# A change to a kernel

A Trainium2 kernel in Tile. Each change is traced through the code before it is run; then its result is given, and at the end why.

## The inputs

From the reference program:

~~~python
D_MODEL = 1024
BATCH = 1
SEQ = 1024
DEPTH = 1
MIX_WIDTH = D_MODEL
A_HEADS = 4
A_DV = MIX_WIDTH // 2 // A_HEADS
A_DK = A_DV // 2
B_HEADS = 4
B_DV = MIX_WIDTH // 2 // B_HEADS
B_DK = B_DV // 2
A_QK = A_HEADS * A_DK
A_V = A_HEADS * A_DV
B_QK = B_HEADS * B_DK
B_V = B_HEADS * B_DV
GLA_RANK = 16
GLA_GATE_TEMP = 16.0
CONV_W = 3
D_FF = 2816
CHUNK = 64
EPS = 1e-6
IN_WIDTHS = (2 * A_QK, A_V, A_V, 4 * A_HEADS, B_QK, B_QK, B_V, B_V, 2 * GLA_RANK)
IN_COLS = 2 * A_QK + A_V + A_V + 4 * A_HEADS + B_QK + B_QK + B_V + B_V + 2 * GLA_RANK
kernel_name = "hybrid_mlstm_gla_convffn_encoder"
_drawn_inputs = setup_inputs
def setup_inputs(seed: int = 0) -> dict:
    key = jax.random.key(seed)
    ks = jax.random.split(key, 20)
    f32 = jnp.float32
    def nrm(k, shape, scale):
        return jax.random.normal(k, shape, f32) * scale
    def gain(k, shape):
        return 1.0 + 0.05 * jax.random.normal(k, shape, f32)
    f_base = jnp.linspace(3.0, 6.0, A_HEADS, dtype=f32)
    i_base = jnp.zeros((A_HEADS,), f32)
    gate_base = jnp.concatenate([i_base, f_base, i_base, f_base])
    return {
        "x": nrm(ks[0], (BATCH, SEQ, D_MODEL), 1.0),
        "norm_mix_pre": gain(ks[1], (DEPTH, D_MODEL)),
        "norm_mix_post": gain(ks[2], (DEPTH, D_MODEL)),
        "norm_ffn_pre": gain(ks[3], (DEPTH, D_MODEL)),
        "norm_ffn_post": gain(ks[4], (DEPTH, D_MODEL)),
        "w_in": nrm(ks[5], (DEPTH, D_MODEL, IN_COLS), D_MODEL ** -0.5),
        "mlstm_gate_b": gate_base + nrm(ks[6], (DEPTH, 4 * A_HEADS), 0.1),
        "mlstm_conv_w": nrm(ks[7], (DEPTH, CONV_W, 2 * A_QK), CONV_W ** -0.5),
        "mlstm_conv_b": nrm(ks[8], (DEPTH, 2 * A_QK), 0.02),
        "mlstm_norm": gain(ks[9], (DEPTH, A_HEADS, A_DV)),
        "gla_w2": nrm(ks[10], (DEPTH, 2, GLA_RANK, B_QK), GLA_RANK ** -0.5),
        "gla_b": nrm(ks[11], (DEPTH, 2, B_QK), 0.02),
        "gla_norm": gain(ks[12], (DEPTH, B_HEADS, B_DV)),
        "w_out": nrm(ks[13], (DEPTH, MIX_WIDTH, D_MODEL), MIX_WIDTH ** -0.5),
        "ffn_w_gate": nrm(ks[14], (DEPTH, D_MODEL, D_FF), D_MODEL ** -0.5),
        "ffn_w_up": nrm(ks[15], (DEPTH, D_MODEL, D_FF), D_MODEL ** -0.5),
        "ffn_conv_w": nrm(ks[16], (DEPTH, CONV_W, D_FF), CONV_W ** -0.5),
        "ffn_conv_b": nrm(ks[17], (DEPTH, D_FF), 0.02),
        "ffn_w_down": nrm(ks[18], (DEPTH, D_FF, D_MODEL), D_FF ** -0.5),
    }
def setup_inputs(seed=0):
    import zlib
    import numpy as np
    out = dict(_drawn_inputs(seed))
    spreads = {}
    factors = {'mlstm_conv_b': 3.319, 'gla_b': 8.0, 'ffn_conv_b': 4.861}
    for name, (base, spread) in spreads.items():
        noise = np.random.default_rng([zlib.crc32(name.encode()), seed]).standard_normal(out[name].shape)
        drawn = base * np.exp(spread * noise) if base else spread * noise
        out[name] = __import__('jax').numpy.asarray(drawn.astype(out[name].dtype))
    for name, factor in factors.items():
        out[name] = (out[name] * factor).astype(out[name].dtype)
    return out
~~~

## The kernel

This version passes the check below. Parts that the changes do not touch are left out, as marked.

~~~python
from contextlib import ExitStack
import numpy as np
import concourse.bass as bass
import concourse.tile as tile
from concourse import mybir
from concourse._compat import with_exitstack
F32 = mybir.dt.float32
F32R = mybir.dt.float32r
U32 = mybir.dt.uint32
AF = mybir.ActivationFunctionType
ALU = mybir.AluOpType
AX = mybir.AxisListType
PSUM = bass.MemoryType.PSUM
P = 128
T = 1024
D = 1024
NK = D // P
NT = T // P
NC = T // P
H = 4
DK = 64
DV = 128
DFF = 2816
WA = 6
RD = 7
NF = DFF // P
EPS = 1e-6
TEMP = 16.0
BIG = 1e30
W_AUX, W_GLA, W_ML, W_OUT = 0.8, 0.25, 0.2, 0.5
C_AQK, C_AV, C_AO, C_AG = 0, 512, 1024, 1536
C_BQ, C_BK, C_BV, C_BR, C_LR = 1552, 1808, 2064, 2576, 3088
def _interleave(*gens):
    live = [[g, w, 0.0] for g, w in gens]
    while live:
        e = min(live, key=lambda v: v[2])
        e[2] += e[1]
        try:
            w = next(e[0])
            if w is not None:
                e[1] = w
        except StopIteration:
            live.remove(e)
@with_exitstack
def tile_encoder_layer(
    ctx: ExitStack,
    tc: tile.TileContext,
    a: dict,
    out: bass.AP,
    scratch=None,
):
    nc = tc.nc
    scratch = scratch or (lambda name, shape: tc.dram_tile(shape, F32, name=name))
    x = a["x"].rearrange("b s d -> (b s) d")
    y_out = out.rearrange("b s d -> (b s) d")
    w_in = a["w_in"][0].rearrange("(k p) n -> p k n", p=P)
    w_out = a["w_out"][0].rearrange("(k p) n -> p k n", p=P)
    w_gate = a["ffn_w_gate"][0].rearrange("(k p) n -> p k n", p=P)
    w_up = a["ffn_w_up"][0].rearrange("(k p) n -> p k n", p=P)
    w_down = a["ffn_w_down"][0].rearrange("(k p) n -> p k n", p=P)
    dqq = scratch("dqq", [NC, DK, H, P])
    dkk = scratch("dkk", [NC, DK, H, P])
    dmqq = scratch("dmqq", [NC, DK, H, P])
    dmk = scratch("dmk", [NC, DK, H, P])
    dS = [scratch(f"dS{c}", [P, H, P + 1]) for c in range(NC)]
    dvb = [scratch(f"dvb{i}", [512, 512]) for i in range(2)]
    dva = [scratch(f"dva{i}", [512, 512]) for i in range(2)]
    dG = [scratch(f"dG{i}", [512, D]) for i in range(2)]
    dyb = [scratch(f"dyb{c}", [P, 512]) for c in range(NC)]
    dya = [scratch(f"dya{c}", [P, 512]) for c in range(NC)]
    drr = [scratch(f"drr{i}", [NC, H, P]) for i in range(2)]
    dri = [scratch(f"dri{i}", [NC, H, P]) for i in range(2)]
    ddec = [scratch(f"ddec{i}", [H, NC]) for i in range(2)]
    dA = [scratch(f"dA{p}", [P, 7, 512]) for p in range(NF // 2)]
    dx2 = [scratch(f"dx2_{t}", [P, D]) for t in range(NT)]
    nc.scalar.preload_act_table_set("natural_log_exp_and_others")
    cst = ctx.enter_context(tc.tile_pool(name="cst", bufs=1))
    ps_ctx = ExitStack()
    mm = ps_ctx.enter_context(tc.tile_pool(name="mm", bufs=3, space=PSUM))
    pe = ps_ctx.enter_context(tc.tile_pool(name="pe", bufs=2, space=PSUM))
    ps = ps_ctx.enter_context(tc.tile_pool(name="ps", bufs=3, space=PSUM))
    ident = cst.tile([P, P], F32, name="ident")
    nc.sync.dma_start(ident, a["cin"][:, 0:128])
    one = cst.tile([P, 1], F32, name="one")
    nc.gpsimd.memset(one, 1.0)
    hg = cst.tile([P, NK, 1], F32, name="hg")
    nc.sync.dma_start(hg[:, 0:4, :], a["mlstm_norm"][0].rearrange("h (d o) -> d h o", o=1))
    nc.sync.dma_start(hg[:, 4:8, :], a["gla_norm"][0].rearrange("h (d o) -> d h o", o=1))
    nc.vector.tensor_scalar(out=hg, in0=hg, scalar1=0.5, scalar2=None, op0=ALU.mult)
    rs2 = cst.tile([P, NT], F32, name="rs2")
    mhalf = cst.tile([P, 8], F32, name="mhalf")
    nc.gpsimd.memset(mhalf, -0.5)
    def split_scaled(hi, lo, src, g):
        nc.scalar.activation(hi, src, AF.Copy, scale=g)
        nc.vector.scalar_tensor_tensor(out=lo, in0=src, scalar=g, in1=hi.bitcast(F32), op0=ALU.mult, op1=ALU.subtract)
    def split(hi, lo, src):
        nc.scalar.copy(out=hi, in_=src)
        nc.vector.tensor_tensor(out=lo, in0=src, in1=hi.bitcast(F32), op=ALU.subtract)
    def rows_of(vec, n=D):
        return vec.rearrange("(o n) -> o n", o=1).broadcast_to([P, n])
    def rsqrt_mean(pool, ss, n, width):
        v = pool.tile([P, width], F32, name="rs_v")
        nc.vector.tensor_scalar(out=v, in0=ss, scalar1=1.0 / n, scalar2=EPS, op0=ALU.mult, op1=ALU.add)
        r = pool.tile([P, width], F32, name="rs_r")
        nc.gpsimd.tensor_tensor(out=r, in0=v, in1=mhalf[:, 0:width], op=ALU.pow)
        return r
    right = ExitStack()
    xt = right.enter_context(tc.tile_pool(name="xt", bufs=1, side="right"))
    wp = right.enter_context(tc.tile_pool(name="wp", bufs=2, side="right"))
    xh = xt.tile([P, NK, T], F32R, name="xh")
    xl = xt.tile([P, NK, T], F32R, name="xl")
    def transpose_split(src, dh, dl, t):
        for g in range(2):
            pt = ps.tile([P, 4, P], F32, name="pt", tag="ps")
            for j in range(4):
                kk = 4 * g + j
                nc.tensor.transpose(pt[:, j, :], src[:, kk * P:(kk + 1) * P], ident)
            split(dh[:, 4 * g:4 * g + 4, t * P:(t + 1) * P], dl[:, 4 * g:4 * g + 4, t * P:(t + 1) * P], pt)
    def wprep(src, segs):
        n = sum(s[1] for s in segs)
        wh = wp.tile([P, NK, 256], F32R, name="wh")
        wl = wp.tile([P, NK, 256], F32R, name="wl")
        for g in range(4):
            raw = wp.tile([P, 2, 256], F32, name="wraw", bufs=3)
            o = 0
            for c0, w in segs:
                nc.sync.dma_start(raw[:, :, o:o + w], src[:, 2 * g:2 * g + 2, c0:c0 + w])
                o += w
            split(wh[:, 2 * g:2 * g + 2, 0:n], wl[:, 2 * g:2 * g + 2, 0:n], raw[:, :, 0:n])
        return wh, wl
    rst = right.enter_context(tc.tile_pool(name="rst", bufs=1, side="right"))
    stg = right.enter_context(tc.tile_pool(name="stg", bufs=2, side="right"))
    mid_ctx = ExitStack()
    mid = mid_ctx.enter_context(tc.tile_pool(name="mid", bufs=1))
    cin = mid.tile([P, 416], F32, name="cin")
    nc.sync.dma_start(cin, a["cin"][:, 128:544])
    cap = [cin[:, 160:288], cin[:, 288:416]]
    bmask = mid.tile([P, 5, 32], U32, name="bmask")
    nc.vector.tensor_copy(bmask, cin[:, 0:160].rearrange("p (m t) -> p m t", t=32))
    def f_block(wh, wl, j, hf):
        acc = mm.tile([P, 512], F32, name="facc", tag="mm")
        cs = slice(j * P, (j + 1) * P)
        hs = slice(hf * 512, (hf + 1) * 512)
        for k in range(NK):
            for n, (w, v) in enumerate(((wh, xh), (wh, xl), (wl, xh))):
                nc.tensor.matmul(acc, w[:, k, cs], v[:, k, hs], start=(k == 0 and n == 0), stop=(k == NK - 1 and n == 2))
        return acc
    def t_block(wh, wl, q):
        acc = mm.tile([P, 2, 256], F32, name="tacc", tag="mm")
        for i in range(2):
            ts = slice((2 * q + i) * P, (2 * q + i + 1) * P)
            for k in range(NK):
                for n, (v, w) in enumerate(((xh, wh), (xh, wl), (xl, wh))):
                    nc.tensor.matmul(acc[:, i, :], v[:, k, ts], w[:, k, :], start=(k == 0 and n == 0), stop=(k == NK - 1 and n == 2))
        return acc
    cols = mid.tile([P, NC, 3, 36], F32, name="cols")
    cw = rst.tile([P, 4, 3], F32, name="cw")
    cb = rst.tile([P, 4, 1], F32, name="cb")
    def load_consts():
        for i in range(4):
            nc.sync.dma_start(cw[:, i, :], a["mlstm_conv_w"][0, :, i * P:(i + 1) * P].rearrange("w p -> p w"))
            nc.sync.dma_start(cb[:, i, :], a["mlstm_conv_b"][0, i * P:(i + 1) * P].rearrange("(p o) -> p o", o=1))
        nc.vector.tensor_scalar(out=cw, in0=cw, scalar1=0.5, scalar2=None, op0=ALU.mult)
        nc.vector.tensor_scalar(out=cb, in0=cb, scalar1=0.5, scalar2=None, op0=ALU.mult)
    dec = mid.tile([P, H, NC], F32, name="dec")
    R = 36
    NS = 304
    sml = rst.tile([P, NT, 48], F32, name="sml")
    s1c = ExitStack()
    s1 = s1c.enter_context(tc.tile_pool(name="s1", bufs=2))
    wh0 = s1.tile([P, NK, NS], F32R, name="wh0", bufs=1)
    wl0 = s1.tile([P, NK, NS], F32R, name="wl0", bufs=1)
    gpre = s1.tile([P, D], F32, name="gpre", bufs=1)
    xins = {}
    def fetch_x(t):
        xins[t] = s1.tile([P, D], F32, name="xin", bufs=3)
        nc.sync.dma_start(xins[t], x[t * P:(t + 1) * P, :])
    def load_x(t):
        if t not in xins:
            fetch_x(t)
        xt_ = xins[t]
        xs = s1.tile([P, D], F32, name="xs")
        ss = s1.tile([P, 1], F32, name="ss")
        nc.scalar.activation(xs, xt_, AF.Square, accum_out=ss)
        r = rsqrt_mean(s1, ss, D, 1)
        nc.vector.scalar_tensor_tensor(out=xs, in0=xt_, scalar=r, in1=gpre, op0=ALU.mult, op1=ALU.mult)
        transpose_split(xs, xh, xl, t)
    fetch_x(0)
# ... lines 189 to 191 left out
    for g in range(4):
        raw = s1.tile([P, 2, NS], F32, name="wraw0", bufs=2)
# ... lines 194 to 199 left out
    for t in range(NT):
# ... lines 201 to 203 left out
        acc = mm.tile([P, NS], F32, name="vacc", tag="mm")
# ... lines 205 to 207 left out
        if t % 4 == 0:
            vst = stg.tile([P, 4, 256], F32, name="stg")
# ... lines 210 to 215 left out
    rw = rctx.enter_context(tc.tile_pool(name="rw", bufs=1))
    lrx = rw.tile([33, T], F32, name="lrx")
    gst = rw.tile([48, T], F32, name="gst")
    w2b = rw.tile([33, H, P], F32, name="w2b")
    gmask = rw.tile([P, H, P + 1], F32, name="gmask")
    gb = rw.tile([R, 2], F32, name="gb")
    accs = [mm.tile([P, 512], F32, name="sacc", tag="mm") for _ in range(2)]
# ... lines 223 to 234 left out
    def gate_rows():
        gi = rw.tile([R, NC, P], F32, name="gi")
        gf = rw.tile([R, NC, P], F32, name="gf")
# ... lines 238 to 251 left out
        lt = rw.tile([R, NC, P], F32, name="lt")
# ... lines 253 to 256 left out
        rmask = rw.tile([R, NC, P], F32, name="rmask")
# ... lines 258 to 260 left out
        rb = rw.tile([R, NC, P], F32, name="rb")
        rm = rw.tile([R, NC, P], F32, name="rm")
        nc.gpsimd.memset(rb, 0.0)
        nc.gpsimd.memset(rm, 0.0)
        for i in range(2):
            rs = slice(32 * i, 32 * i + 4)
            v = (lambda z: flat(z)[rs, :]) if i == 0 else (lambda z: flat(z)[rs, :][:, ::-1])
            nc.vector.tensor_tensor_scan(v(rb), v(rmask), v(gf), 0.0, ALU.mult, ALU.add)
            nc.vector.tensor_tensor_scan(v(rm), v(gf), v(gi), 0.0, ALU.add, ALU.max)
        yield
        sm = rw.tile([R, 4, NC], F32, name="sm")
        nc.gpsimd.memset(sm, 0.0)
        for i in range(2):
            rs = slice(32 * i, 32 * i + 4)
            e = P - 1 if i == 0 else 0
            nc.vector.tensor_copy(sm[rs, 0, :], rb[rs, :, e])
            nc.vector.tensor_copy(sm[rs, 1, :], rm[rs, :, e])
# ... lines 278 to 281 left out
        dcr = rw.tile([R, NC], F32, name="dcr")
# ... lines 283 to 299 left out
        for c in range(NC):
            pt = ps.tile([P, 3, 36], F32, name="ptc", tag="ps")
# ... lines 302 to 304 left out
    def gla_decay():
        for c in range(NC):
            z = ps.tile([P, H, P], F32, name="z", tag="ps")
            for h in range(H):
                nc.tensor.matmul(z[:, h, :], w2b[:, h, :], lrx[:, c * P:(c + 1) * P], start=True, stop=True)
            e = rw.tile([P, H, P], F32, name="dD", bufs=2)
# ... lines 311 to 313 left out
            A = rw.tile([P, H, P + 1], F32, name="dA", bufs=2)
# ... lines 315 to 322 left out
    def heads(dst, j):
        return dst[:, :, 2 * j:2 * j + 2, :].rearrange("c d h t -> h d c t")
    def put(dst, s, j):
        v = s.rearrange("p (c t) -> p c t", t=P)
        for i in range(2):
            nc.sync.dma_start(heads(dst, j)[i], v[64 * i:64 * i + 64])
    def in_bqk(c0, dst, scale):
        wh, wl = wprep(w_in, ((c0, 256),))
        yield
        for j in range(2):
            s = stg.tile([P, T], F32, name="stg")
            for hf in range(2):
                acc = f_block(wh, wl, j, hf)
                nc.scalar.mul(out=s[:, hf * 512:(hf + 1) * 512], in_=acc, mul=scale)
                yield
            put(dst, s, j)
    def in_v(c0, dst, gs=(0, 1)):
        for g in gs:
            wh, wl = wprep(w_in, ((c0 + 256 * g, 256),))
            yield
            for q in range(4):
                if q % 2 == 0:
                    s = stg.tile([P, 4, 256], F32, name="stg")
                acc = t_block(wh, wl, q)
                nc.scalar.copy(out=s[:, 2 * (q % 2):2 * (q % 2) + 2, :], in_=acc)
                if q % 2:
                    nc.sync.dma_start(dst[q // 2].rearrange("(t p) n -> p t n", p=P)[:, :, 256 * g:256 * g + 256], s)
                yield
    def in_aqk():
        for g in range(2):
            wh, wl = wprep(w_in, ((C_AQK + 256 * g, 256),))
            yield
            for j in range(2):
                i = 2 * g + j
                s = stg.tile([P, T], F32, name="stg")
                edge = stg.tile([P, 1], F32, name="edge")
                for hf in range(2):
# ... lines 360 to 364 left out
                    if hf == 0:
                        nc.vector.tensor_copy(edge, acc[:, 511:512])
                    else:
                        nc.vector.scalar_tensor_tensor(out=s[:, 512:513], in0=edge, scalar=cw[:, i, 0:1], in1=s[:, 512:513], op0=ALU.mult, op1=ALU.add)
                        nc.vector.scalar_tensor_tensor(out=s[:, 511:512], in0=acc[:, 0:1], scalar=cw[:, i, 2:3], in1=s[:, 511:512], op0=ALU.mult, op1=ALU.add)
                    yield
                for hf in range(2):
                    th = pe.tile([P, 512], F32, name="th", tag="pe")
                    v = s[:, hf * 512:(hf + 1) * 512]
                    nc.scalar.activation(th, v, AF.Tanh)
                    nc.vector.scalar_tensor_tensor(out=v, in0=th, scalar=1.0, in1=v, op0=ALU.add, op1=ALU.mult)
                put(dmqq if g == 0 else dmk, s, j)
        done["aqk"] = True
    def in_gate(c0, off, silu):
        for g in range(2):
            wh, wl = wprep(w_in, ((c0 + 256 * g, 256),))
            yield
            for q in range(4):
                if q % 2 == 0:
                    s = stg.tile([P, 4, 256], F32, name="stg")
# ... lines 385 to 392 left out
    def chain(*gs):
        for g in gs:
            yield from g
    done = {"y": 0}
    mctx = ExitStack()
    def mix():
# ... lines 399 to 404 left out
        gp = mctx.enter_context(tc.tile_pool(name="gp", bufs=2, reuse_waits="tile"))
        mslots = gp.tile([P, NC, H, P + 1], F32, name="mslots", bufs=1)
        def slot_edges(s):
            nc.gpsimd.memset(s[0:64, 0], 0.0)
            nc.gpsimd.memset(s[64:128, NC - 1], 0.0)
        slot_edges(mslots)
        def v_tile(pool, src, c):
            v = pool.tile([P, H, P + 1], F32, name="v")
            nc.sync.dma_start(v[:, :, 0:P], src[c // 4][(c % 4) * P:(c % 4 + 1) * P, :].rearrange("t (h e) -> t h e", e=P))
            return v
        def load(pool, name, src, bufs=2):
            t = pool.tile([P, H, P], F32, name=name, bufs=bufs)
            for i in range(2):
                nc.sync.dma_start(t[64 * i:64 * i + 64], src)
            return t
        def state_out(sl, c, parts):
            for h0, n, u in parts:
                if c < NC - 1:
                    nc.scalar.copy(out=sl[0:64, c + 1, h0:h0 + n, :], in_=u[0:64])
                if c > 0:
                    nc.scalar.copy(out=sl[64:128, c - 1, h0:h0 + n, :], in_=u[64:128])
        def state_step(sl, sc, c, d):
            o = c + 1 if d == 0 else c - 1
            rs = slice(64 * d, 64 * d + 64)
            for h in range(H):
                nc.vector.scalar_tensor_tensor(out=sl[rs, o, h, :], in0=sl[rs, c, h, :], scalar=sc(c, h)[rs], in1=sl[rs, o, h, :], op0=ALU.mult, op1=ALU.add)
        def head_norm(pool, o, dst):
            sq = pool.tile([P, P], F32, name="sq")
            ss = pool.tile([P, H], F32, name="ss")
            for h in range(H):
                nc.scalar.activation(sq, o[:, h, :], AF.Square, accum_out=ss[:, h:h + 1])
            r = rsqrt_mean(pool, ss, DV, H)
            yv = pool.tile([P, H, P], F32, name="yv")
            nc.vector.tensor_tensor(out=yv, in0=o, in1=r.rearrange("p (h o) -> p h o", o=1).broadcast_to([P, H, P]), op=ALU.mult)
            nc.sync.dma_start(dst, yv.rearrange("p h e -> p (h e)"))
        def gla():
            lctx = ExitStack()
            lp = lctx.enter_context(tc.tile_pool(name="lp", bufs=2, reuse_waits="tile"))
            w2k = lambda name, bufs=2: lp.tile([P, H, P], F32, name=name, bufs=bufs)
            slots = lp.tile([P, NC, H, P], F32, name="slots", bufs=1)
            slot_edges(slots)
            kz = {hh: lp.tile([P, H, P], F32, name=f"kz{hh}", bufs=1) for hh in (16, 8, 4, 2, 1)}
            for z in kz.values():
                nc.gpsimd.memset(z, 0.0)
            gam = lp.tile([P, NC, H], F32, name="gam", bufs=1)
            bc = lambda z, n: z.broadcast_to([n, H, P])
            live = {}
            def edge_decay(S, rows_x, rows_d):
                X, tot = S[:, :, 0:P], S[:, :, P:P + 1]
                Dt = w2k("D")
                nc.gpsimd.tensor_tensor(out=Dt[rows_d], in0=X[rows_d], in1=bc(tot[rows_d], 64), op=ALU.subtract)
                E = pe.tile([P, H, P], F32, name="E", tag="pe")
                nc.scalar.activation(E[rows_x], X[rows_x], AF.Exp, scale=1.0 / TEMP)
                nc.scalar.activation(E[rows_d], Dt[rows_d], AF.Exp, scale=-1.0 / TEMP)
                return E
            lo, hi = slice(0, 64), slice(64, 128)
            def states():
                for c in range(NC):
                    S = lp.tile([P, H, P + 1], F32, name="S")
# ... lines 464 to 467 left out
                    E = edge_decay(S, hi, lo)
# ... lines 469 to 471 left out
                    pt = ps.tile([P, H, P], F32, name="ptk", tag="ps")
                    for h in range(H):
                        nc.tensor.transpose(pt[:, h, :], kd[:, h, :], ident)
                    KT = w2k("KT", 1)
                    nc.scalar.copy(out=KT, in_=pt)
                    U = ps.tile([P, H, P], F32, name="U", tag="ps")
# ... lines 478 to 486 left out
            def levels(c):
                S = lp.tile([P, H, P + 1], F32, name="S")
# ... lines 489 to 495 left out
                X = S[:, :, 0:P]
                Pt = w2k("Pt")
                acc = lp.tile([P, H, 32], F32, name="acc")
                mi = 0
                for L in (64, 32, 16, 8, 4, 2, 1):
# ... lines 501 to 505 left out
                    E = pe.tile([P, H, P], F32, name="E", tag="pe")
# ... lines 507 to 509 left out
                    Q = w2k("Q")
                    if L == 64:
                        nc.vector.tensor_tensor(out=Q, in0=E, in1=z64, op=ALU.mult)
                    elif L == 32:
                        nc.vector.tensor_tensor(out=Q, in0=E, in1=qq, op=ALU.mult)
                        K = w2k("K", 1)
                        nc.vector.tensor_tensor(out=K, in0=E, in1=kk, op=ALU.mult)
                    else:
                        nc.vector.tensor_tensor(out=Q, in0=E, in1=qq, op=ALU.mult)
                        K = kz[L]
# ... lines 520 to 522 left out
                    if L == 64:
                        sc = ps.tile([P, H, 64], F32, name="sc", tag="ps")
# ... lines 525 to 529 left out
                    else:
                        sc = ps.tile([P, H, 32], F32, name="sc", tag="ps")
                        for h in range(H):
                            for b in range(4):
                                bs = slice(32 * b, 32 * b + 32)
                                if L == 32:
                                    ob = slice(32 * (b ^ 1), 32 * (b ^ 1) + 32)
                                    rs = lo if b % 2 == 0 else hi
                                    nc.tensor.matmul(sc[bs, h, :], K[rs, h, bs], Q[rs, h, ob], start=True, stop=True)
                                else:
                                    nc.tensor.matmul(sc[bs, h, :], K[:, h, bs], Q[:, h, bs], start=True, stop=True)
                        if L == 32:
# ... lines 542 to 544 left out
                        elif L == 16:
                            nc.scalar.copy(out=acc, in_=sc)
                        else:
                            nc.vector.copy_predicated(acc, bmask[:, mi:mi + 1, :].broadcast_to([P, H, 32]), sc)
                            mi += 1
                    yield
                sc = ps.tile([P, H, 32], F32, name="sc", tag="ps")
# ... lines 552 to 559 left out
                E = edge_decay(S, lo, hi)
# ... lines 561 to 564 left out
            def finish(c):
                Pt, qd = live.pop(c)
                v = v_tile(lp, dvb, c)
                o = ps.tile([P, H, P], F32, name="o", tag="ps")
                for h in range(H):
                    nc.tensor.matmul(o[:, h, :], Pt[:, h, :], v[:, h, 0:P], start=True, stop=False)
                    nc.tensor.matmul(o[:, h, :], qd[:, h, :], slots[:, c, h, :], start=False, stop=True)
                head_norm(lp, o, dyb[c])
                yield
# ... lines 574 to 582 left out
        def mlstm():
# ... lines 584 to 586 left out
            lp = lctx.enter_context(tc.tile_pool(name="ml", bufs=2, reuse_waits="tile"))
            w2k = lambda name, bufs=2: lp.tile([P, H, P], F32, name=name, bufs=bufs)
            def states():
                for c in range(NC):
                    kk = lp.tile([DK, H, P], F32, name="kk")
# ... lines 592 to 594 left out
                    pt = ps.tile([P, H, 64], F32, name="ptm", tag="ps")
                    for h in range(H):
                        nc.tensor.transpose(pt[:, h, :], kk[:, h, :], ident[0:64, 0:64])
                    KT = w2k("KT")
# ... lines 599 to 602 left out
                    for g in range(2):
                        U = ps.tile([P, 2, 256], F32, name="Um", tag="ps")
# ... lines 605 to 615 left out
            for c in range(NC):
                kk = lp.tile([DK, H, P], F32, name="kk")
# ... lines 618 to 621 left out
                RB = lp.tile([P, 2, H, P], F32, name="RB")
                RI = w2k("RI")
# ... lines 624 to 626 left out
                sr = ps.tile([P, H, P], F32, name="sr", tag="ps")
# ... lines 628 to 630 left out
                for i in range(2):
                    R_ = RB[:, i]
# ... lines 633 to 641 left out
                for g in range(2):
                    nds, rd = [], lp.tile([P, 2, 2], F32, name="rd")
                    for i in range(2):
                        nd = ps.tile([P, 2, 256], F32, name="nd", tag="ps")
# ... lines 646 to 673 left out
    def out_weights():
        op = ow["p"] = octx.enter_context(tc.tile_pool(name="op", bufs=1, reuse_waits="tile"))
        woh = ow["h"] = op.tile([P, NK, D], F32R, name="woh")
        wol = ow["l"] = op.tile([P, NK, D], F32R, name="wol")
        gpost = ow["gpost"] = op.tile([P, D], F32, name="gpost")
        nc.sync.dma_start(gpost, rows_of(a["norm_mix_post"][0]))
        for k in range(NK):
            raw = op.tile([P, D], F32, name="oraw", tag="yv", bufs=2)
# ... lines 682 to 688 left out
    def prep(t):
        yv = ow["p"].tile([P, D], F32, name="yv", tag="yv", bufs=2)
        nc.sync.dma_start(yv[:, 0:512], dya[t])
        nc.sync.dma_start(yv[:, 512:1024], dyb[t])
        gv = ow["p"].tile([P, D], F32, name="gv")
        nc.sync.dma_start(gv, dG[t // 4][(t % 4) * P:(t % 4 + 1) * P, :])
        nc.vector.scalar_tensor_tensor(out=yv[:, 0:512], in0=gv[:, 0:512], scalar=1.0, in1=yv[:, 0:512], op0=ALU.add, op1=ALU.mult)
        nc.vector.tensor_tensor(out=yv[:, 512:1024], in0=gv[:, 512:1024], in1=yv[:, 512:1024], op=ALU.mult)
        ys[t] = []
        for g in range(2):
            pt = ps.tile([P, 4, P], F32, name="pt", tag="ps")
            for j in range(4):
                nc.tensor.transpose(pt[:, j, :], yv[:, (4 * g + j) * P:(4 * g + j + 1) * P], ident)
            yh = ow["p"].tile([P, 4, P], F32R, name="yh", bufs=2)
            yl = ow["p"].tile([P, 4, P], F32R, name="yl", bufs=2)
            split(yh, yl, pt)
            ys[t].append((yh, yl))
    def proj():
        yield from in_bqk(C_BK, dkk, 1.0)
        yield from in_bqk(C_BQ, dqq, 0.125)
        done["bq"] = True
        yield from in_v(C_BV, dvb, (1,))
        done["bv"] = True
        yield from in_aqk()
        yield from in_v(C_AV, dva)
        done["av"] = True
        yield from in_gate(C_AO, 0, False)
        yield from in_gate(C_BR, 512, True)
        done["gate"] = True
        right.close()
    _interleave((proj(), 1.0), (mix(), 1.0))
    bctx = ExitStack()
    bp = bctx.enter_context(tc.tile_pool(name="bp", bufs=1, side="right", reuse_waits="tile"))
    fw = bctx.enter_context(tc.tile_pool(name="fw", bufs=1, side="right", reuse_waits="tile"))
    hctx = ExitStack()
    nt_p = hctx.enter_context(tc.tile_pool(name="nt", bufs=1, side="right", reuse_waits="tile"))
    B = {n: [bp.tile([P, 4, 512], F32R, name=f"{n}_{i}") for i in range(2)] for n in ("B11", "B21")}
    fcw = bp.tile([P, NF, 3], F32, name="fcw")
    fcb = bp.tile([P, NF, 1], F32, name="fcb")
    nc.sync.dma_start(fcw, a["ffn_conv_wt"])
    nc.sync.dma_start(fcb, a["ffn_conv_bt"])
    N = {n: nt_p.tile([P, 4, 512], F32, name=f"n{n}") for n in ("11", "12", "21", "22", "x")}
    gfp = bp.tile([P, NK, 1], F32, name="gfp")
    nc.sync.dma_start(gfp, a["norm_ffn_pre"][0].rearrange("(k p o) -> p k o", p=P, o=1))
    def put_op(ops, name, v):
        h = fw.tile([P, 4, P], F32R, name="ah", bufs=WA)
        l = fw.tile([P, 4, P], F32R, name="al", bufs=WA)
        split(h, l, v)
        ops[name] = (h, l)
    def mlp_weights(src, p, ops=None):
        r = []
        for j in range(2):
            raw = fw.tile([P, 4, 256], F32, name="fraw", bufs=2)
            nc.sync.dma_start(raw, src[:, 4 * j:4 * j + 4, 256 * p:256 * p + 256])
            r.append(raw)
        A11, A12, A21, A22 = r[0][:, :, 0:P], r[1][:, :, 0:P], r[0][:, :, P:256], r[1][:, :, P:256]
        def add(name, x0, x1, op):
            t = fw.tile([P, 4, P], F32, name=name)
            nc.vector.tensor_tensor(out=t, in0=x0, in1=x1, op=op)
            return t
        if ops is None:
            ops = {}
            put_op(ops, "A11", A11)
            put_op(ops, "A12", A12)
        yield ops
        S1 = add("sa", A21, A22, ALU.add)
        S2 = add("sb", S1, A11, ALU.subtract)
        put_op(ops, "S2", S2)
        put_op(ops, "S1", S1)
        S3 = add("sa", A11, A21, ALU.subtract)
        put_op(ops, "S3", S3)
        put_op(ops, "A22", A22)
        nc.vector.tensor_tensor(out=S2, in0=A12, in1=S2, op=ALU.subtract)
        put_op(ops, "S4", S2)
        yield
    owp, woh, wol = ow["p"], ow["h"], ow["l"]
    op = octx.enter_context(tc.tile_pool(name="op2", bufs=1, reuse_waits="tile"))
    def tt_(o, x0, x1, op):
        nc.vector.tensor_tensor(out=o, in0=x0, in1=x1, op=op)
    def finish(t, xr, dg, pool, tag):
        ts = slice((t % 4) * P, (t % 4 + 1) * P)
        for g in range(2):
            pt = pool.tile([P, 4, P], F32, name="pt", tag=tag)
            for j in range(4):
                nc.tensor.matmul(pt[:, j, :], xr[:, (4 * g + j) * P:(4 * g + j + 1) * P], dg, start=True, stop=True)
            n = N[("11", "21", "12", "22")[g + 2 * (t // 4)]][:, :, ts]
            for j in range(4):
                nc.scalar.activation(n[:, j, :], pt[:, j, :], AF.Copy, scale=gfp[:, 4 * g + j, :])
            if t < 4:
                h, l = B["B11" if g == 0 else "B21"]
                split(h[:, :, ts], l[:, :, ts], n)
        if t >= 4:
            v = {n: N[n][:, :, ts] for n in N}
            tt_(v["x"], v["12"], v["11"], ALU.subtract)
            tt_(v["11"], v["22"], v["x"], ALU.subtract)
            tt_(v["12"], v["22"], v["12"], ALU.subtract)
            tt_(v["21"], v["21"], v["11"], ALU.subtract)
    def mm_out(t, accs, g):
        yh, yl = ys[t][g]
        for j in range(4):
            k = 4 * g + j
            for n, (v, w) in enumerate(((yh, woh), (yh, wol), (yl, woh))):
                for hf in range(2):
                    nc.tensor.matmul(accs[hf], v[:, j, :], w[:, k, hf * 512:(hf + 1) * 512],
                                     start=(k == 0 and n == 0), stop=(k == NK - 1 and n == 2))
    def mean_rsqrt(src, junk, gain=None):
        s2 = op.tile([P, 2], F32, name="os2", bufs=2)
        v = op.tile([P, 2], F32, name="os3", bufs=2)
        for hf in range(2):
            nc.scalar.activation(junk[hf], src[hf], AF.Square, accum_out=s2[:, hf:hf + 1])
            if gain is not None:
                tt_(src[hf], src[hf], gain[:, hf * 512:(hf + 1) * 512], ALU.mult)
        nc.vector.tensor_scalar(out=v[:, 0:1], in0=s2[:, 0:1], scalar1=1.0 / D, scalar2=EPS, op0=ALU.mult, op1=ALU.add)
        nc.vector.scalar_tensor_tensor(out=v[:, 1:2], in0=s2[:, 1:2], scalar=1.0 / D, in1=v[:, 0:1], op0=ALU.mult, op1=ALU.add)
        r = op.tile([P, 1], F32, name="or", bufs=2)
        nc.gpsimd.tensor_tensor(out=r, in0=v[:, 1:2], in1=mhalf[:, 0:1], op=ALU.pow)
        return r
    def post(t, accs, xr):
        junk = ps.tile([P, 512], F32, name="junk", tag="ps")
        r = mean_rsqrt(accs, (junk, junk), ow["gpost"])
        xs = [xr[:, hf * 512:(hf + 1) * 512] for hf in range(2)]
        for hf in range(2):
            nc.vector.scalar_tensor_tensor(out=xs[hf], in0=accs[hf], scalar=r, in1=xs[hf], op0=ALU.mult, op1=ALU.add)
        nc.sync.dma_start(dx2[t], xr)
        r = mean_rsqrt(xs, accs)
        dg = op.tile([P, P], F32, name="dg", bufs=2)
        nc.vector.tensor_scalar(out=dg, in0=ident, scalar1=r, scalar2=None, op0=ALU.mult)
        return xr, dg
    pend = None
    for t in range(NT):
        xr = op.tile([P, D], F32, name="xr", bufs=2)
        nc.sync.dma_start(xr, x[t * P:(t + 1) * P, :])
        accs = [mm.tile([P, 512], F32, name="oacc", tag="mm"), pe.tile([P, 512], F32, name="oacc1", tag="pe")]
        mm_out(t, accs, 0)
        if t + 1 < NT:
            prep(t + 1)
        mm_out(t, accs, 1)
        new = post(t, accs, xr)
        if pend is not None:
            finish(t - 1, *pend, ps, "ps")
        pend = new
        if t == 2:
            wg0 = mlp_weights(w_gate, 0)
            og0, ou0 = next(wg0), {}
            for j, n in enumerate(("A11", "A12")):
                raw = N["x"][:, :, j * P:(j + 1) * P]
                nc.sync.dma_start(raw, w_up[:, 4 * j:4 * j + 4, 0:P])
                put_op(ou0, n, raw)
            next(wg0)
    ps_ctx.close()
    fctx = ExitStack()
    fps = ctx.enter_context(tc.tile_pool(name="fps", bufs=8, space=PSUM, reuse_waits="tile"))
    def product(A, b):
        acc = fps.tile([P, 512], F32, name="pr", tag="pr")
        for k in range(4):
            for n, (i, j) in enumerate(((0, 0), (0, 1), (1, 0))):
                nc.tensor.matmul(acc, A[i][:, k, :], B[b][j][:, k, :], start=(k == 0 and n == 0), stop=(k == 3 and n == 2))
        return acc
    early = lambda ops: [product(ops["A11"], "B11"), product(ops["A12"], "B21")]
    ga = early(og0)
    finish(NT - 1, *pend, fps, "pr")
    ua = early(ou0)
    octx.close()
    pre = ctx.enter_context(tc.tile_pool(name="pre", bufs=3, reuse_waits="tile"))
    tp = fctx.enter_context(tc.tile_pool(name="tp", bufs=1, reuse_waits="tile"))
    for n in ("T2", "T1", "T3", "T4", "B22"):
        B[n] = [tp.tile([P, 4, 512], F32R, name=f"{n}_{i}") for i in range(2)]
    def put_b(n, v):
        for k in range(4):
            split(B[n][0][:, k], B[n][1][:, k], v[:, k])
    put_b("T2", N["11"])
    put_b("T1", N["x"])
    put_b("T3", N["12"])
    put_b("T4", N["21"])
    put_b("B22", N["22"])
    hctx.close()
    fk = fctx.enter_context(tc.tile_pool(name="fk", bufs=1, reuse_waits="tile"))
    def strassen(ops, c11, c12, c21, c22, early=None):
        add = lambda o, x0, x1: nc.vector.tensor_tensor(out=o, in0=x0, in1=x1, op=ALU.add)
        tmp = lambda n: fk.tile([P, 512], F32, name=n)
        p1, u2, u3 = tmp("p1"), tmp("u2"), tmp("u3")
        pa, pb = early or (product(ops["A11"], "B11"), product(ops["A12"], "B21"))
        nc.scalar.copy(out=p1, in_=pa)
        add(c11, p1, pb)
        add(u2, p1, product(ops["S2"], "T2"))
        p5 = product(ops["S1"], "T1")
        add(u3, u2, product(ops["S3"], "T3"))
        add(c22, u3, p5)
        add(u2, u2, p5)
        add(c21, u3, product(ops["A22"], "T4"))
        add(c12, u2, product(ops["S4"], "B22"))
    h0, h1 = slice(0, 512), slice(512, 1024)
    for p in range(NF // 2):
        def weights(src, ops=None):
            w = mlp_weights(src, p, ops)
            r = next(w)
            next(w)
            return r
        og = og0 if p == 0 else weights(w_gate)
        ou = weights(w_up, ou0 if p == 0 else None)
        G = [fk.tile([P, T], F32, name=f"G{i}") for i in range(2)]
        strassen(og, G[0][:, h0], G[0][:, h1], G[1][:, h0], G[1][:, h1], ga if p == 0 else None)
        acts = []
        for i in range(2):
            f, g = 2 * p + i, G[i]
            s = fk.tile([P, T], F32, name="s", bufs=3)
            nc.scalar.activation(s, g, AF.Identity, scale=fcw[:, f, 1:2], bias=fcb[:, f, :])
            nc.vector.scalar_tensor_tensor(out=s[:, 1:T], in0=g[:, 0:T - 1], scalar=fcw[:, f, 0:1], in1=s[:, 1:T], op0=ALU.mult, op1=ALU.add)
            nc.vector.scalar_tensor_tensor(out=s[:, 0:T - 1], in0=g[:, 1:T], scalar=fcw[:, f, 2:3], in1=s[:, 0:T - 1], op0=ALU.mult, op1=ALU.add)
            nc.scalar.activation(s, s, AF.Gelu_apprx_tanh)
            acts.append(s)
        U = [fk.tile([P, T], F32, name=f"U{i}") for i in range(2)]
        strassen(ou, U[0][:, h0], U[0][:, h1], U[1][:, h0], U[1][:, h1], ua if p == 0 else None)
        for i in range(2):
            nc.vector.tensor_tensor(out=acts[i], in0=acts[i], in1=U[i], op=ALU.mult)
        a0, a1 = acts
        sx = fk.tile([P, 3, 512], F32, name="sx")
        tt_(sx[:, 0], a0[:, h1], a1[:, h1], ALU.add)
        tt_(sx[:, 1], sx[:, 0], a0[:, h0], ALU.subtract)
        tt_(sx[:, 2], a1[:, h0], sx[:, 1], ALU.subtract)
        tt_(a0[:, h1], a0[:, h0], a0[:, h1], ALU.subtract)
        for j, v in enumerate((a0.rearrange("p (j t) -> p j t", j=2), a1.rearrange("p (j t) -> p j t", j=2), sx)):
            eng = nc.gpsimd if p == NF // 2 - 1 else nc.sync
            eng.dma_start(dA[p][:, 2 * j:min(2 * j + 2 + (j == 2), 7)], v)
    fctx.close()
    bctx.close()
    dl = ctx.enter_context(tc.tile_pool(name="dl", bufs=1, reuse_waits="tile"))
    dr = ctx.enter_context(tc.tile_pool(name="dr", bufs=1, side="right", reuse_waits="tile"))
    NP = NF // 2
    X, Z, Y = ([dr.tile([P, 512], F32, name=f"{n}{p}") for p in range(NP)] for n in "XZY")
    do = ctx.enter_context(tc.tile_pool(name="do", bufs=1, reuse_waits="tile"))
    gfpost = do.tile([P, D], F32, name="gfpost")
    nc.sync.dma_start(gfpost, rows_of(a["norm_ffn_post"][0]))
    p1, p5, u2, c12 = ([do.tile([P, 512], F32, name=f"d{n}{i}") for i in range(4)] for n in ("p1", "p5", "u2", "c12"))
    sq = do.tile([P, NT, 2], F32, name="sq")
    sv = do.tile([P, NT, 2], F32, name="sv")
    HC = (h0, h1)
    def quarter(dst, p, i, j):
        nc.sync.dma_start(dst, w_down[:, 2 * p + i, HC[j]])
    def right_operand(name, p):
        if name == "B11":
            quarter(X[p], p, 0, 0)
        elif name == "T1":
            quarter(Z[p], p, 0, 1)
            tt_(X[p], Z[p], X[p], ALU.subtract)
        elif name == "T2":
            quarter(Y[p], p, 1, 1)
            tt_(X[p], Y[p], X[p], ALU.subtract)
        elif name == "T3":
            tt_(Z[p], Y[p], Z[p], ALU.subtract)
            return Z[p]
        elif name == "B21":
            quarter(Y[p], p, 1, 0)
        elif name == "T4":
            tt_(X[p], X[p], Y[p], ALU.subtract)
        return Y[p] if name in ("B22", "B21") else X[p]
    slot = [0]
    def operands(aj, bn, p):
        ar = pre.tile([P, 512], F32, name="ar")
        nc.sync.dma_start(ar, dA[p][:, aj])
        br = right_operand(bn, p)
        s = slot[0] % RD
        slot[0] += 1
        r = [dl.tile([P, 512], F32R, name=f"{n}{s}") for n in ("dah", "dal", "dwh", "dwl")]
        split(r[0], r[1], ar)
        split(r[2], r[3], br)
        return r
    def down_product(aj, bn, tail=0):
        accs = [fps.tile([P, 512], F32, name="pr", tag="pr") for _ in range(4)]
        held = []
        def mms(i, p, o):
            ts = slice(i * P, (i + 1) * P)
            for n, (v, w) in enumerate(((0, 2), (0, 3), (1, 2))):
                nc.tensor.matmul(accs[i], o[v][:, ts], o[w], start=(p == 0 and n == 0), stop=(p == NP - 1 and n == 2))
        for p in range(NP):
            o = operands(aj, bn, p)
            if p >= NP - tail:
                held.append((p, o))
                continue
            for i in range(4):
                mms(i, p, o)
        if held:
            for i in range(4):
                for p, o in held:
                    mms(i, p, o)
        return accs
    def partial(t, c, j):
        junk = do.tile([P, 512], F32, name="junk", bufs=2)
        nc.scalar.activation(junk, c, AF.Square, accum_out=sq[:, t, j:j + 1])
        g = c if j else do.tile([P, 512], F32, name="cg", bufs=2)
        tt_(g, c, gfpost[:, HC[j]], ALU.mult)
        if j:
            nc.vector.tensor_scalar(out=sv[:, t, 0:1], in0=sq[:, t, 1:2], scalar1=1.0 / D, scalar2=EPS, op0=ALU.mult, op1=ALU.add)
        return g
    def complete(t, c0, c1):
        x2 = do.tile([P, D], F32, name="x2", bufs=4)
        nc.sync.dma_start(x2, dx2[t])
        c0 = partial(t, c0, 0)
        nc.vector.scalar_tensor_tensor(out=sv[:, t, 1:2], in0=sq[:, t, 0:1], scalar=1.0 / D, in1=sv[:, t, 0:1], op0=ALU.mult, op1=ALU.add)
        r = do.tile([P, 1], F32, name="r", bufs=2)
        nc.gpsimd.tensor_tensor(out=r, in0=sv[:, t, 1:2], in1=mhalf[:, 0:1], op=ALU.pow)
        for j, c in enumerate((c0, c1)):
            v = x2[:, HC[j]]
            nc.vector.scalar_tensor_tensor(out=v, in0=c, scalar=r, in1=v, op0=ALU.mult, op1=ALU.add)
            nc.sync.dma_start(y_out[t * P:(t + 1) * P, HC[j]], v)
    for i, v in enumerate(down_product(0, "B11")):
        nc.scalar.copy(out=p1[i], in_=v)
    for i, v in enumerate(down_product(4, "T1")):
        nc.scalar.copy(out=p5[i], in_=v)
    for i, v in enumerate(down_product(5, "T2")):
        tt_(u2[i], p1[i], v, ALU.add)
        tt_(c12[i], u2[i], p5[i], ALU.add)
    for i, v in enumerate(down_product(6, "B22")):
        tt_(c12[i], c12[i], v, ALU.add)
        partial(i, c12[i], 1)
    for i, v in enumerate(down_product(1, "T3")):
        tt_(u2[i], u2[i], v, ALU.add)
        tt_(p5[i], u2[i], p5[i], ALU.add)
        partial(4 + i, p5[i], 1)
    for i, v in enumerate(down_product(2, "B21")):
        tt_(p1[i], p1[i], v, ALU.add)
        complete(i, p1[i], c12[i])
    for i, v in enumerate(down_product(3, "T4", RD - 1)):
        tt_(u2[i], u2[i], v, ALU.subtract)
        complete(4 + i, u2[i], p5[i])
_INS = ['x', 'norm_mix_pre', 'norm_mix_post', 'norm_ffn_pre', 'norm_ffn_post', 'w_in', 'mlstm_gate_b', 'mlstm_conv_w',
        'mlstm_conv_b', 'mlstm_norm', 'gla_w2', 'gla_b', 'gla_norm', 'w_out', 'ffn_w_gate', 'ffn_w_up', 'ffn_conv_w',
        'ffn_conv_b', 'ffn_w_down']
def _host(inputs):
    arrays = {n: np.ascontiguousarray(inputs[n]) for n in _INS}
    arrays['ffn_conv_wt'] = np.ascontiguousarray(arrays.pop('ffn_conv_w')[0].reshape(3, NF, P).transpose(2, 1, 0))
    arrays['ffn_conv_bt'] = np.ascontiguousarray(arrays.pop('ffn_conv_b')[0].reshape(NF, P).T[:, :, None])
    cin = np.zeros((P, 544), np.float32)
    cin[:, 0:128] = np.eye(P)
    s, t = np.arange(P)[:, None], np.arange(32)[None, :]
    for i, b in enumerate((16, 8, 4, 2, 1)):
        cin[:, 128 + 32 * i:160 + 32 * i] = (s % 32) // b == t // b
    t = np.arange(P)[None, :]
    cin[:, 288:416] = np.where(s <= t, BIG, -BIG)
    cin[:, 416:544] = np.where(s >= t, BIG, -BIG)
    arrays['cin'] = cin
    return arrays
def kernel(**inputs):
    import concourse.bacc as _bacc
    from concourse.bass_utils import run_bass_kernel_spmd as _run
    nc = _bacc.Bacc("TRN2", target_bir_lowering=False, num_devices=1)
    host = _host(inputs)
    arrays, aps = {}, {}
    for name, arr in host.items():
        arrays[f"in_{name}_dram"] = arr
        aps[name] = nc.dram_tensor(f"in_{name}_dram", arr.shape, mybir.dt.from_np(arr.dtype), kind="ExternalInput").ap()
    out = nc.dram_tensor("out_0_dram", (1, T, D), F32, kind="ExternalOutput").ap()
    with tile.TileContext(nc) as tc:
        tile_encoder_layer(tc, aps, out)
    r = _run(nc, [arrays], core_ids=[0])
    return r.results[0]["out_0_dram"]
~~~

## The check

Each version is built for the chip and then run in the instruction-level simulator with its race detector on. The run must end, and the outputs must be finite and agree with the reference within bounds. A version can fail by a data race, a semaphore race, a deadlock, NaN or inf, wrong values, a read of memory that it has not written, or a refusal by the build. The simulator fills memory that was never written with NaN and refuses most reads of bytes that still belong to an earlier tile. Tile gives a tile its slot at its first write; tiles of one tag take their slots in the order in which the code first writes them, while other ready work may be reordered; a deadlock over slots is found when the kernel is built.

## Change 1, to the kernel above

~~~diff
--- before.py
+++ after.py
@@ -23,6 +23,7 @@
 DFF = 2816
 WA = 6
 RD = 7
+RE = 2
 NF = DFF // P
 EPS = 1e-6
 TEMP = 16.0
@@ -850,6 +851,11 @@
     ua = early(ou0)
     octx.close()
     pre = ctx.enter_context(tc.tile_pool(name="pre", bufs=3, reuse_waits="tile"))
+    early_ring = ctx.enter_context(tc.tile_pool(name="ering", bufs=1, reuse_waits="tile"))
+    for q in range(RE):
+        for n in ("dah", "dal", "dwh", "dwl"):
+            early_ring.tile([P, 512], F32R, name=f"{n}{q}")
+    XE = [early_ring.tile([P, 512], F32, name=f"X{p}") for p in range(RE)]
     tp = fctx.enter_context(tc.tile_pool(name="tp", bufs=1, reuse_waits="tile"))
     for n in ("T2", "T1", "T3", "T4", "B22"):
         B[n] = [tp.tile([P, 4, 512], F32R, name=f"{n}_{i}") for i in range(2)]
@@ -915,7 +921,8 @@
     dl = ctx.enter_context(tc.tile_pool(name="dl", bufs=1, reuse_waits="tile"))
     dr = ctx.enter_context(tc.tile_pool(name="dr", bufs=1, side="right", reuse_waits="tile"))
     NP = NF // 2
-    X, Z, Y = ([dr.tile([P, 512], F32, name=f"{n}{p}") for p in range(NP)] for n in "XZY")
+    X, Z, Y = ([dr.tile([P, 512], F32, name=f"{n}{p}") for p in range(RE if n == "X" else 0, NP)] for n in "XZY")
+    X = XE + X
     do = ctx.enter_context(tc.tile_pool(name="do", bufs=1, reuse_waits="tile"))
     gfpost = do.tile([P, D], F32, name="gfpost")
     nc.sync.dma_start(gfpost, rows_of(a["norm_ffn_post"][0]))
@@ -949,7 +956,7 @@
         br = right_operand(bn, p)
         s = slot[0] % RD
         slot[0] += 1
-        r = [dl.tile([P, 512], F32R, name=f"{n}{s}") for n in ("dah", "dal", "dwh", "dwl")]
+        r = [(early_ring if s < RE else dl).tile([P, 512], F32R, name=f"{n}{s}") for n in ("dah", "dal", "dwh", "dwl")]
         split(r[0], r[1], ar)
         split(r[2], r[3], br)
         return r
~~~

### Trace

1. The diff, hunk by hunk.
- Hunk 1 adds `RE = 2`.
- Hunk 2 opens the SBUF pool `ering` (`bufs=1`, default side, on `ctx`) after `pre` and before `tp`. It calls `tile()` for eight F32R tags `dah0` to `dwl1` and drops the results, then makes the F32 tiles `XE`, named `X0` and `X1`.
- Hunk 3 builds `X` in `dr` for p = 2..10 only and prepends `XE`. `Z` and `Y` keep p = 0..10.
- Hunk 4 sends ring positions s = 0, 1 of `operands` to `early_ring`; s = 2..6 stay in `dl`.
- No instruction or PSUM tile is added or removed.

2. Do the indices of `X` still match? `range(2, 11)` gives `X2`..`X10`, nine tiles, and `XE + X` has eleven, equal to `NP = 22 // 2`. `X[p]` is still the tile named `X{p}`.

3. Who writes `X[0]` and `X[1]` first? `down_product(0, "B11")` reaches `quarter(X[p], p, 0, 0)`, a DMA of `w_down[:, 2 * p, h0]`, 128 x 512 F32, over the whole tile. The first read, `split(r[2], r[3], br)`, follows it. The in-place subtractions of T1, T2 and T4 act on the same tile object, where Tile tracks them.

4. The ring by hand: 7 products x 11 trips give `slot[0]` = 0..76. Trips 0 and 1 use `ering`, trips 2..6 `dl`, and trip 7 returns to `dah0`. Trip 38 has s = 3. In the last product, slots 66..76, p = 0..4 have s = 3, 4, 5, 6, 0 and run their matmuls at once. With `tail = 6`, p = 5..10 are held on s = 1..6. Can a held tile wait on itself? The six positions are distinct, and p = 5 reuses s = 1 from slot 64, whose matmuls come earlier in the code, so no cycle forms.

5. Do the eight dropped tiles block their tags? Each tag has one slot, and a tile takes its slot at its first write. No line writes or reads these eight, so they hold nothing when `split(r[0], r[1], ar)` first writes `dah0`. They appear meant to size the pool early. The Trainium skill does not say how a never-written tile is treated, and no finding rests on it.

6. Can the new writes land on live data? They now may run during the MLP loop, once `dA[0]` is stored; `ar` is read from `dA[p]`, which Tile orders behind that store. `ering` opens after `octx.close()`, so its bytes may be former `op` or `op2` bytes, as for `pre`; it carries `reuse_waits="tile"`. It opens before `tp` and `fk` and outlives them. Operands stay F32R or F32 in SBUF, on ScalarE, VectorE, TensorE and the sync DMA, each of the same dtype as before. The early matmuls take four `pr` tiles, but first writes of that tag follow code order, so they come after every `strassen` product.

7. Space in the MLP phase, per partition. `ering` holds 8 x 2048 + 2 x 2048 = 20480 bytes, and it is live beside `tp`, `fk`, `bp` and `fw`.
- `cst`: 512 + 4 + 32 + 32 + 32 = 612.
- `pre`: 3 x 2048 = 6144.
- `tp`: ten tiles of 8192 = 81920.
- `fk`: `p1`, `u2`, `u3` 6144; `G0`, `G1` 8192; `s` 12288; `U0`, `U1` 8192; `sx` 6144; together 40960.
- `bp`: four `B` tiles 32768, `fcw` 264, `fcb` 88, `gfp` 32; together 33152.
- `fw`: `ah` and `al` 2 x 6 x 2048 = 24576, `fraw` 8192, `sa` and `sb` 4096; together 36864.

The sum without `ering` is 199652 bytes; with it, 220132. The Trainium skill, "SBUF — State Buffer", puts usable space on trn2 at about 208 KiB, 212992 bytes, once the 16 KiB descriptor scratch is reserved. The passing total sits 13340 below that; the new one is 7140 above, before padding.

8. The earlier moment, when `tp` fills and `nt` is still open: 612 + 6144 + 81920 + 33152 + 36864 + 40960 (five `N` tiles of 8192) = 199652 again. With `ering` it is 220132, provided the dropped calls size the pool. The overflow then shows at `tp`, before `fk`.

9. Could `ering` be smaller while `tp` and `fk` live? If the dropped tiles reserved nothing, `XE` alone gives 203748, which fits. But `operands` later puts the same eight tags in that pool, which lies beneath `tp`, and tag sizes cover all tiles of a tag, so the 20480 bytes belong to the pool. Against the full 224 KiB, 229376 bytes, the total would fit; the kernel issues `eng = nc.gpsimd` DMAs, which use the descriptor scratch.

10. The down phase is unchanged in total: `dl` loses 16384 bytes and `dr` 4096, all moved to `ering`. The pools `mid` and `gp` are closed, if at all, in lines left out; they could only raise the sums.

11. Weighing. Indices, first writes and slot order close in steps 2 to 6. The space sum of steps 7 and 8 exceeds the usable SBUF by about 7 KiB on every schedule and is met at build time, before any run. The doubt left is the exact limit. The build is expected to refuse the kernel for lack of SBUF space.

Verdict before the run: the build refuses it (chance of passing: 27 in 100).

### Result

The version was refused by the build.

~~~text
ValueError: Not enough space for pool "tp" with 80 kb per partition, max_allocated=0 in MemoryType.SB. There was 72.8125 kb per partition left
  Pool allocated at kernel.py:859
  line 1049, in kernel: tile_encoder_layer(tc, aps, out)
~~~

## Trying a fix

Step 8 found it: pool "tp" needs its 81920 bytes, the message's 80 kb, while `nt` and the 20480-byte `ering` are open, and 72.8125 kb remains. The deficit is 7.1875 kb. Setting `RE` to 1 returns 10 kb and keeps an early ring position and early `X0`.

~~~diff
--- before.py
+++ after.py
@@ -24,5 +24,5 @@
 WA = 6
 RD = 7
-RE = 2
+RE = 1
 NF = DFF // P
 EPS = 1e-6
~~~

`ering` shrinks to five tiles, 10240 bytes, so 82.8125 kb is left for the 80 kb of "tp". After `nt` closes, `fk` takes the same 40960 bytes. `X` keeps eleven entries, and position 1 returns to `dl`. The margin is only 2.8125 kb. The refusal came before any run, so a fault in the never-written tiles or in the early operand writes could still be hidden; slot order by the code argues against it. Chance of passing: 85 in 100.

The patched version passed the check.

The pass confirms that `RE = 1` makes `tp` fit and that the never-written tiles and early operand writes, the risks in the forecast, bring no fault that the check finds; it was not run on a chip. The patch cures the fault by shrinking the live footprint. It gives up half of the change: ring position 1 and `X1` are no longer early. No other way to free the missing 7360 bytes was tried.

## Why change 1 failed

The rule is that a pool must fit in the SBUF left beside the pools still open. It comes from the refusal itself and from the limit that step 7 takes from the Trainium skill. Before the change no `ering` lay beneath `tp`, so its bytes were free there: the same pools left 95040 bytes for the 81920 that `tp` needs.

On a chip. The build refuses this version, so no program exists and nothing reaches a chip.

The trace in hindsight. Step 6 has a false clause: it lets the new writes run "once `dA[0]` is stored". Only `dah` and `dal` depend on `dA[p]`; the load of `X[0]` and its split into `dwh0` and `dwl0` depend on `w_down` and need not wait for that store. This did not bear on the result. Step 8 decided it and holds: it placed the overflow "at `tp`, before `fk`", and step 7's excess of 7140 bytes before padding is 220 short of the real one.

The result settles the doubt over the limit. The open pools, 138212 bytes, and the remainder reported, 74560 bytes, make 212772, near 212992 and far from 229376. It also shows `ering` counted at its full 20480 bytes when `tp` is placed, which step 8 assumed and step 9 argued. Step 5 inferred that never-written tiles block nothing; the patched version keeps four such calls and passes. Step 10 rested on left-out lines for `mid` and `gp`; the sum leaves no room for either.

To carry over. When a change opens a pool in an earlier phase so that later work can start sooner, add its full size, every tag included, to the pools open at each later pool opening. Compare each sum with about 208 KiB per partition, including the moment before a temporary pool such as `nt` closes.
